# A change to a kernel

A Trainium2 kernel in raw Bass. Each change is traced through the code before it is run; then its result is given, and at the end why.

## The inputs

From the reference program:

~~~python
D_MODEL = 1024
BATCH = 1
SEQ = 256
DEPTH = 1
CHUNK = 64
EPS = 1e-6
NEG_BIG = -1e30
HG_HEADS = 8
HG_DK = 128
HG_DV = 128
HG_QK = HG_HEADS * HG_DK
HG_W = HG_HEADS * HG_DV
ML_HEADS = 4
ML_DQK = 128
ML_DV = 256
ML_CONV = 4
ML_QK = ML_HEADS * ML_DQK
ML_W = ML_HEADS * ML_DV
MB_HEADS = 16
MB_P = 64
MB_GROUPS = 4
MB_N = 128
MB_CONV = 4
MB_W = MB_HEADS * MB_P
MB_CONV_DIM = MB_W + 2 * MB_GROUPS * MB_N
D_FF = 2816
FFN_CONV = 3
N_BRANCH = 3
IN_SPLITS = (HG_QK, HG_QK, HG_W, HG_W,
             2 * ML_QK, ML_W, 2 * ML_HEADS, ML_W,
             MB_W, MB_CONV_DIM, MB_HEADS,
             N_BRANCH * D_MODEL)
N_IN = sum(IN_SPLITS)
DEPTH_2 = 2
GRID_W = 64
CTX_LEN = 256
A_WIDTH = D_MODEL // 4
A_GROUPS = 4
A_GDIM = A_WIDTH // A_GROUPS
CHUNK_2 = 128
B_HEAD_DIM = 64
B_HEADS = (D_MODEL // 2) // B_HEAD_DIM
B_KV_HEADS = B_HEADS // 4
B_WIDTH = B_HEADS * B_HEAD_DIM
WINDOW = 128
BLOCK = 128
C_V_DIM = 64
C_QK_DIM = C_V_DIM // 2
C_HEADS = (D_MODEL // 4) // C_V_DIM
def setup_inputs(seed=0):
    out = dict(first_inputs(seed))
    for name, value in second_inputs(seed + 1).items():
        if name != "x":
            out[name + "_2"] = value
    return out
def setup_inputs(seed=0):
    import zlib
    import numpy as np
    out = dict(_drawn_inputs(seed))
    spreads = {}
    factors = {'hg_norm_g': 3.815,
     'ml_conv_b': 8.0,
     'ml_norm_g': 4.073,
     'mb_conv_b': 4.33,
     'ffn_conv_b': 4.489,
     'b_ada_2': 4.096,
     'norm1_g_2': 8.0,
     'norm2_g_2': 8.0,
     'a_bs_2': 8.0,
     'b_qnorm_2': 8.0,
     'b_knorm_2': 8.0,
     'b_sink_2': 8.0,
     'c_qnorm_2': 8.0,
     'c_knorm_2': 8.0,
     'c_lam_2': 8.0,
     'c_subln_2': 64.0,
     'conv_b_2': 8.0}
    for name, (base, spread) in spreads.items():
        noise = np.random.default_rng([zlib.crc32(name.encode()), seed]).standard_normal(out[name].shape)
        drawn = base * np.exp(spread * noise) if base else spread * noise
        out[name] = jnp.asarray(drawn.astype(out[name].dtype))
    for name, factor in factors.items():
        out[name] = (out[name] * factor).astype(out[name].dtype)
    return out
~~~

## The kernel

This version passes the check below. Parts that the changes do not touch are left out, as marked.

~~~python
from contextlib import ExitStack, contextmanager
import numpy as np
import concourse.bass as bass
from concourse import mybir
F32 = mybir.dt.float32
F32R = mybir.dt.float32r
U8 = mybir.dt.uint8
ALU = mybir.AluOpType
ACT = mybir.ActivationFunctionType
AX = mybir.AxisListType
P = 128
D = 1024
DT = D // P
S = 256
# ... lines 15 to 20 left out
FFT = FF // P
N_ADA = 6 * DT
RING = 3
UNIT = 256
SLOT = DT * UNIT
FFH = FFT // 2
BANK = 512
LEVELS = [64, 32, 16, 8, 4, 2, 1]
LAYERS = 2
ARENA = 16896
HYBRID = 16640 + DT * 80
class Signal:
    def __init__(self, handle):
        self.handle, self.base, self.total = handle, 0, 0
    def one(self):
        self.total += 1
        return self.handle, 1
    def dma(self):
        self.total += 16
        return self.handle, 16
    def at(self, n):
        return self.handle, self.base + n
SECTIONS = (("q", 4), ("f", 4), ("v", 4), ("g", 4), ("ml_v", 4), ("ml_qk", 4), ("xbc", 8), ("ml_o", 4), ("gate0", 4),
            ("br_hg", 4), ("z", 4), ("gate1", 4), ("br_ml", 4), ("gate2", 4), ("br_mb", 4), ("out", 4))
PLACES = [(name, u) for name, n in SECTIONS for u in range(n)]
UNITS = len(PLACES)
START = {name: PLACES.index((name, 0)) for name, _ in SECTIONS}
# ... lines 48 to 53 stand in the diff
        self.psum = ctx.enter_context(nc.psum_tensor("acc_psum", [P, 8, BANK], F32))
        self.ring = self.sbuf("ring", [P, RING, SLOT])
        self.loaded = [self.sig(f"weights_loaded_{i}") for i in range(RING)]
        self.high, self.low = (self.sbuf(n, [P, 2, SLOT], F32R) for n in ("w_high", "w_low"))
        self.high_ready = self.sig("weights_high_ready")
        self.low_ready = {e: self.sig(f"weights_low_ready_{e}") for e in ("pool", "dve")}
        self.stream = []
        self.released = self.sides = 0
        self.taken = 0
    def sbuf(self, name, shape, dt=F32):
        return self.ctx.enter_context(self.nc.sbuf_tensor(name + "_sb", shape, dt))
    def sig(self, name):
        if name not in self.signals:
            self.signals[name] = Signal(self.ctx.enter_context(self.nc.semaphore(name)))
        return self.signals[name]
# ... lines 69 to 78 left out
    def wait_loaded(self, eng, c):
        eng.wait_ge(self.loaded[c % RING].handle, 16 * (c // RING + 1))
    def place(self, g):
        split = [c for c, (_, y) in enumerate(self.stream) if y]
        return split[g] if g < len(split) else None
# ... lines 84 to 110 left out
    def release(self, sp, g, side=None):
        c1 = self.place(g)
        c1 = len(self.stream) - 1 if c1 is None else c1
        for c in range(self.released, c1 + 1):
            if self.stream[c][1]:
                handle, before = self.low_parts(c)
                sp.wait_ge(handle, before + 2)
            else:
                self.sides += 1
                sp.wait_ge(*side.multiplied.at(self.sides))
            self.load(sp, c + RING)
        self.released = c1 + 1
# ... lines 123 to 137 left out
class Modulation:
    GROUPS = 4
    RESULTS = UNIT
    def __init__(self, core, cond, select, bias, result, sums):
        self.core, self.cond, self.select, self.bias, self.result, self.sums = core, cond, select, bias, result, sums
        self.taken = 0
        self.multiplied, self.copied, self.summed = (core.sig(n) for n in ("mod_multiplied", "mod_copied", "mod_summed"))
    def multiply(self, pe, n, c):
        core, slot = self.core, self.core.ring[:, c % RING, :].rearrange("p (k n) -> p k n", k=DT)
# ... lines 147 to 155 left out
        mm.then_inc(*self.multiplied.one())
    def copy(self, dve, n):
        dve.wait_ge(*self.multiplied.at(n + 1))
        if n >= 2:
            dve.wait_ge(*self.summed.at(n - 1))
        self.core.nc.vector.tensor_copy(self.sums[:, n % 2, :], self.core.psum[:, 7, 0:UNIT]).then_inc(*self.copied.one())
    def reduce(self, pe, n, m):
        core = self.core
        pe.wait_ge(*self.copied.at(n + 1))
        for j in range(UNIT // P):
            o = self.RESULTS + 2 * (UNIT // P * m + j)
            mm = core.nc.tensor.matmul(core.psum[:, 7, o:o + 2], self.sums[:, n % 2, j * P:(j + 1) * P],
                                       self.select, start=True, stop=True, skip_group_check=True)
        mm.then_inc(*self.summed.one())
    def read(self, dve, count, m0, n):
        nc = self.core.nc
        dve.wait_ge(*self.summed.at(count))
# ... lines 173 to 178 stand in the diff
        self.cols = slice(s * S, (s + 1) * S)
    def pair(self, p):
        return self.squares[:, p, :].rearrange("p (a b) -> p a b", a=2)
    def v(self, t):
        return self.squares[:, t // 2, t % 2 * S:(t % 2 + 1) * S]
class TokenNorm:
    def __init__(self, core, name, X, H, streams, ident, bank):
        self.core, self.X, self.H, self.streams, self.ident, self.bank = core, X, H, streams, ident, bank
        self.n = 2 * len(streams)
        self.tokens = core.norm_tokens[:, (4 if name == "context" else 0):][:, 0:self.n]
        self.squared, self.summed, self.rooted, self.turned, self.spread_out = (core.sig(f"{name}_norm_{n}") for n in (
            "squared", "summed", "rooted", "turned", "spread"))
        self.valued, self.highed, self.lowed = ([core.sig(f"{name}_norm_{n}_{k}") for k in range(len(streams))] for n in (
            "valued", "high_ready", "low_ready"))
        self.owners = [st for st in streams if st.own]
        self.before = {id(x): x.total for x in [self.squared, self.summed, self.rooted, self.turned, self.spread_out]
                       + self.valued + self.highed + self.lowed}
    def at(self, signal, n):
        return signal.handle, self.before[id(signal)] + n
    def square(self, act, p):
        for st in self.owners:
            self.core.nc.scalar.activation(st.pair(p), self.X[:, 2 * p:2 * p + 2, st.cols], ACT.Square).then_inc(*self.squared.one())
    def sums(self, pe, p):
        core = self.core
# ... lines 203 to 215 left out
        core = self.core
# ... lines 217 to 222 left out
        core, per = self.core, self.n // len(biases)
        act.wait_ge(*self.at(self.summed, 1))
        for i, bias in enumerate(biases):
# ... lines 226 to 232 left out
        core = self.core
# ... lines 234 to 240 left out
    def value(self, dve, t, k=0):
# ... lines 242 to 287 left out
class NormBehind(Hook):
    def __init__(self, norm, written, pairs):
        self.norm, self.written, self.pairs = norm, written, pairs
    def pe(self, pe, n):
        if n - 1 in self.pairs:
            self.norm.sums(pe, self.pairs[n - 1])
    def act(self, act, n):
        if n - 1 in self.pairs:
            p = self.pairs[n - 1]
            act.wait_ge(*self.written.at(2 * p + 2))
            self.norm.square(act, p)
class ContextAhead(Hook):
    def __init__(self, norm, eps):
        self.norm, self.eps = norm, eps
# ... lines 302 to 306 left out
    def act(self, act, n):
        if n == 1:
            act.wait_ge(self.norm.core.sig("context_ready").handle, 16)
# ... lines 310 to 316 left out
    def dve(self, dve, link, n):
        if n == 6:
            self.norm.reciprocal(dve)
        if 9 <= n < 13:
            for t in (2 * n - 18, 2 * n - 17):
                self.norm.value(dve, t)
        if 10 <= n < 14:
# ... lines 324 to 331 stand in the diff
        if n == 2:
            lamc = self.core.lam
            act.wait_ge(*self.steps.at(1))
            self.core.nc.scalar.activation(lamc[:, 0:2], lamc[:, 0:2], ACT.Exp).then_inc(*self.steps.one())
    def dve(self, dve, link, n):
        core, nc, pv, lamc, scratch = self.core, self.core.nc, self.pv, self.core.lam, self.core.lam[:, 4:]
        if n == 1:
            lp = pv(f"lam{self.i}", 4)
            for m in range(2):
# ... lines 341 to 347 stand in the diff
                link(nc.vector.tensor_tensor(gains[:, half], gains[:, half], gcol, ALU.mult))
            if self.i == 0:
# ... lines 350 to 358 left out
class Store(Hook):
    def __init__(self, core, out, X, written):
        self.core, self.out, self.X, self.written, self.stored = core, out, X, written, core.sig("output_stored")
    def sp(self, sp, t):
        sp.wait_ge(*self.written.at(t + 1))
        sp.dma_start(self.out[t * P:(t + 1) * P, :], self.X[:, t, 0:S]).then_inc(*self.stored.dma())
class BranchNorm:
    def __init__(self, core, b, src, gain, gate, roots, per_root, Y):
        self.core, self.b, self.src, self.gain, self.gate, self.roots, self.per, self.Y = core, b, src, gain, gate, roots, per_root, Y
        self.root0 = (0, 4, 6)[b]
        self.squared, self.summed, self.rooted, self.valued, self.high, self.low = (core.sig("branch_" + n) for n in (
            "squared", "summed", "rooted", "valued", "high_ready", "low_ready"))
# ... lines 371 to 412 left out
    at, n = {}, 0
    for name, w in items:
        at[name] = (n, w)
# ... lines 416 to 427 left out
CON_AT, CON_N = pack_columns(CONS)
LEV_N = (len(LEVELS) + 1) * P
def build(nc, a, out):
    with ExitStack() as ctx:
        core = Core(nc, ctx)
        sb, sig = core.sbuf, core.sig
        par = sb("par", [P, PAR_N])
        con = sb("con", [P, CON_N])
        X = sb("X", [P, DT, 2 * S])
        H = tuple(sb(n, [P, DT, 2 * S], F32R) for n in ("h_high", "h_low"))
        core.ones = sb("ones", [P, P])
        core.eps = sb("eps", [P, 4 + LAYERS])
        core.norm_sq = sb("norm_sq", [P, 4, 512])
        core.norm_rt = sb("norm_rt", [P, 2048])
        core.norm_tokens = sb("norm_tokens", [P, 8])
# ... lines 443 to 449 stand in the diff
        core.mod_gains = sb("mod_gains", [P, 2, DT, 2])
        core.lam = sb("lam", [P, 4 + 64])
        def pr(name, i=0, n=1):
            o = PAR_AT[name][0] + i
            return par[:, o:o + n]
        def pv(name, a_):
            o, w = PAR_AT[name]
            return par[:, o:o + w].rearrange("p (a b) -> p a b", a=a_)
        def cn(name, i=0, n=None):
            o, w = CON_AT[name]
            return con[:, o + i:o + i + (w if n is None else n)]
        def view(o, a_, b_):
            assert o + a_ * b_ <= HYBRID, (o, a_, b_)
            return core.arena[:, o:o + a_ * b_].rearrange("p (a b) -> p a b", a=a_)
        ident = cn("ident")
        causal = cn("causal")
        stream, counts = core.stream, [0, 0]
# ... lines 467 to 473 stand in the diff
                stream.append((a[name][n], low if i else first))
                if i in rides:
                    modulation_slot()
        w_in_at = {"q": 0, "f": 4, "v": 8, "g": 12, "ml_qk": 16, "ml_v": 20, "ml_o": 24, "z": 28, "xbc": 32,
                   "gate0": 40, "gate1": 44, "gate2": 48}
# ... lines 479 to 496 stand in the diff
        assert counts == [NM, NM]
        with nc.Block() as core.block:
# ... lines 499 to 501 left out
            def _(sp):
                for half in range(2):
                    sp.dma_start(X[:, 4 * half:4 * half + 4, 0:S], a["x"].rearrange("(k p) t -> p k t", p=P)[:, 4 * half:4 * half + 4, :])\
                        .then_inc(*x_ready[half].dma())
                o_, w_ = CON_AT["ident"]
                sp.dma_start(con[:, o_:o_ + w_], a["con"][:, o_:o_ + w_]).then_inc(*sig("identity_ready").dma())
                core.load(sp, 0)
                sp.dma_start(par[:, :], a["par"]).then_inc(*par_ready.dma())
            @core.block.vector
            def _(dve):
# ... lines 512 to 515 left out
                nc.vector.memset(cond[:, :, :], 0.0).then_inc(*const_set.one())
            @contextmanager
            def arena(name):
# ... lines 519 to 528 stand in the diff
                ctx = Stream(1, lambda t: gains[:, 0, t, 1:2], shift(1), core.norm_sq)
                if i == 0:
                    own = Stream(0, lambda t: core.first_gain[:, t:t + 1], shift(0), rt, core.first_weight)
                    return (TokenNorm(core, "stream", X, H, [own, Stream(0, None, None, rt, own=False)], ident, 6),
                            TokenNorm(core, "context", X, H, [ctx], ident, 7))
                return TokenNorm(core, "stream", X, H, [ctx, Stream(0, lambda t: gains[:, 0, t, 0:1], shift(0), rt)], ident, 6), None
            written = sig("proj_bank_free")
            xnorm, cnorm = norms_of(0)
# ... lines 537 to 541 left out
            for i in range(LAYERS):
                last = i == LAYERS - 1
                T = S if last else 2 * S
                def residual(part):
                    def f(n_, ps):
                        for s_ in range(T // S):
                            ins = nc.vector.scalar_tensor_tensor(X[:, n_, s_ * S:(s_ + 1) * S], ps[:, s_ * S:(s_ + 1) * S],
                                                                 adaM[i][:, part * DT + n_, s_:s_ + 1], X[:, n_, s_ * S:(s_ + 1) * S],
# ... lines 550 to 577 stand in the diff
    Y = tuple(p[:, :, S:2 * S] for p in H)
    spare = X[:, :, S:2 * S]
# ... lines 580 to 598 left out
    rt = core.norm_rt
# ... lines 600 to 602 left out
    products = {1: flat(f)}
    at = 0
    for L in (2, 4, 8, 16, 32, 64):
        products[L] = core.norm_sq[:, :, :].rearrange("p a b -> p (a b)")[:, at:at + W8 // L]
# ... lines 607 to 612 left out
    par_ready, const_set, con_ready, cond_ready = (sig(n) for n in (
# ... lines 614 to 622 left out
        return sum(1 for i in range(n) if by_dve(i) == dve)
    def unit_read(n):
        return (dve_read if by_dve(n) else act_read).at(reads_before(n + 1, by_dve(n)))
    def section_read(name):
        n = START[name] + sum(1 for s, _ in PLACES if s == name) - 1
# ... lines 628 to 636 stand in the diff
        "hg_scores_ready", "hg_scores_read", "hg_q_ready", "hg_k_ready", "hg_block_products_ready", "hg_out_ready"))
# ... lines 638 to 666 left out
    def hg_queries(dve, n, h4):
        L = levels[n]
# ... lines 669 to 672 left out
        half = L // 2
        if half > 1:
            dve.wait_ge(*tot.at(4 * (n - 2) + h4 - 3))
        at, by = blocks(q, h4, half, 1), total(half, h4, 0)
# ... lines 677 to 681 left out
        half = levels[n] // 2
        if half > 1:
            dve.wait_ge(*tot.at(4 * (n - 2) + h4 - 3))
        at = blocks(k, h4, half, 0)
# ... lines 686 to 835 left out
    tr, trr, cb, cbr = sig("mb_x_turned"), sig("mb_x_read"), sig("mb_cb_ready"), sig("mb_cb_read")
# ... lines 837 to 922 left out
        ins = nc.vector.scalar_tensor_tensor(ytmp, xbc[:, XS + j, :], pr("mb_d", j), psum[:, 5 + j % 2, 0:S], ALU.mult, ALU.add)
# ... lines 924 to 926 left out
    with core.phase() as block:
        @block.sync
        def _(sp):
            for c in range(1, RING):
                core.load(sp, c)
# ... lines 932 to 938 stand in the diff
            sp.wait_ge(*ml.low.at(8))
            sp.dma_start(X[:, :, S:2 * S], a["ctx"].rearrange("(k p) t -> p k t", p=P)).then_inc(*sig("context_ready").dma())
            sp.wait_ge(core.sig("constants_ready").handle, 16)
        @block.tensor
        def _(pe):
            def operand(name, u, kk):
# ... lines 945 to 953 left out
            def unit(n):
# ... lines 955 to 959 left out
                for a_ in range(2 * DT):
# ... lines 961 to 968 left out
                    else:
                        mm = product(nc, ps, [p[:, kk, j * P:(j + 1) * P] for p in w], [p[:, kk, 0:S] for p in x],
# ... lines 971 to 986 stand in the diff
            norm1.spread(pe)
            for n in range(UNITS):
                if n == 1:
                    pe.wait_ge(con_ready.handle, 16)
# ... lines 991 to 1021 left out
                        mb.sums(pe, p, 3 if n == 53 else 4)
# ... lines 1023 to 1029 stand in the diff
            def high(n):
                if n >= 2:
# ... lines 1032 to 1067 left out
            def conv_silu(n):
# ... lines 1069 to 1078 left out
                nc.scalar.activation(dst, conv_tmp[:, s:s + 2, :], ACT.Silu).then_inc(*conv_read.one())
            act.wait_ge(*const_set.at(1))
            nc.scalar.activation(norm1.tokens, core.eps[:, 0:2], ACT.Sqrt)
            for p in range(DT // 2):
                if p % 2 == 0:
                    act.wait_ge(x_ready[p // 2].handle, 16)
                norm1.square(act, p)
            core.split_high(act, 0)
# ... lines 1087 to 1093 stand in the diff
                if n >= 1:
                    evict(n - 1)
# ... lines 1096 to 1152 left out
        def _(dve):
# ... lines 1154 to 1174 left out
            def evict(n):
# ... lines 1176 to 1184 left out
                if name == "out":
                    nc.vector.tensor_tensor(X[:, here, 0:S], ps, X[:, here, 0:S], ALU.add).then_inc(*dve_read.one())
# ... lines 1187 to 1192 left out
                tmp = gated_tmp.rearrange("p (a b) -> p a b", a=2)
# ... lines 1194 to 1206 left out
            dve.wait_ge(par_ready.handle, 16)
            norm1.parts(dve)
# ... lines 1209 to 1220 stand in the diff
                if n < UNITS:
                    low(n + 1)
# ... lines 1223 to 1229 stand in the diff
                    nc.vector.tensor_copy(lv, lv_in).then_inc(*mk_kept.one())
                    dve.wait_ge(*mk_kept.at(2))
# ... lines 1232 to 1269 left out
                if START["out"] >= n > START["br_mb"]:
                    u = n - 1 - START["br_mb"]
                    dve.wait_ge(*mixed_high.at(u + 1))
# ... lines 1273 to 1294 stand in the diff
            for n in range(units):
                w = core.parts(g0 + n, DT, UNIT)
                for j in range(2):
                    i = 2 * n + j
                    if i >= len(banks):
                        pe.wait_ge(*free.at(i - len(banks) + 1))
                    else:
                        for handle, value in first_use.get(banks[i], ()):
                            pe.wait_ge(handle, value)
                    for at, k in enumerate(order if i == 0 else range(DT)):
                        if j == 0:
                            core.wait_parts(pe, g0 + n, k, DT)
                        if i == 0:
                            operand(pe, k)
# ... lines 1309 to 1322 stand in the diff
            for n in range(units):
# ... lines 1324 to 1329 stand in the diff
        @block.gpsimd
        def _(pool):
# ... lines 1332 to 1334 left out
        def _(dve):
            for n in range(units):
                core.split_low(dve, g0 + n + 1, "dve")
# ... lines 1338 to 1348 stand in the diff
    n = FFT if seg == 1 else FFH
    with (nc.sbuf_tensor(f"u_high{tag}", [P, n, T], F32R) as uh, nc.sbuf_tensor(f"u_low{tag}", [P, n, T], F32R) as ul,
          nc.sbuf_tensor(f"u_filtered{tag}", [P, 4, T], F32) as tmp):
        def conv3(link, ch, o, ps):
            t = o.rearrange("p (s t) -> p s t", s=seg)
            pp = ps[:, 0:T].rearrange("p (s t) -> p s t", s=seg)
            for k in [k for k in range(3) if k != lead]:
                d = lead - k
                a, b = (t[:, :, d:S], pp[:, :, 0:S - d]) if d > 0 else (t[:, :, 0:S + d], pp[:, :, -d:S])
# ... lines 1358 to 1376 stand in the diff
    g0 = core.taken
    core.taken += n_units
    def bank(i):
        return psum[:, banks[i % len(banks)], :]
# ... lines 1381 to 1387 stand in the diff
                w = core.parts(g0 + n, DT, UNIT)
                together = norm is not None and n == 0
                for a_ in range(2 * DT):
                    k, j = (a_ // 2, a_ % 2) if together else (a_ % DT, a_ // DT)
                    i = 2 * n + j
                    if k == 0 and i >= len(banks):
                        pe.wait_ge(*free.at(i - len(banks) + 1))
                    elif k == 0:
                        for handle, value in first_use.get(banks[i], ()):
                            pe.wait_ge(handle, value)
                    if j == 0:
                        core.wait_parts(pe, g0 + n, k, DT)
# ... lines 1400 to 1406 left out
        def _(dve):
            link = linker(dve, core.sig("dve_chain"))
            def multiply(n):
                dve.wait_ge(*sil.at(n + 1))
                g = tmp[:, 2 * (n % 2), :]
                link(nc.vector.tensor_tensor(g, g, tmp[:, 2 * (n % 2) + 1, :], ALU.mult))
                dve.sem_inc(*prod.one())
# ... lines 1414 to 1422 left out
            for n in range(n_units + 1):
                if n:
                    convolve(n - 1, 1)
                if n < n_units:
# ... lines 1427 to 1432 stand in the diff
        def _(act):
# ... lines 1434 to 1443 left out
            act.wait_ge(*done_before.at(0))
# ... lines 1445 to 1466 left out
def down(core, u, T, both, banks, first_use, residual, hooks, side, rides):
# ... lines 1468 to 1470 left out
    units = per * DT
    kept = per * FFH
    g0 = core.taken
    core.taken += units
    m0 = 0
    if side:
        m0 = side.taken
# ... lines 1478 to 1480 left out
    with core.phase() as block:
        @block.sync
        def _(sp):
# ... lines 1484 to 1488 left out
        def _(pe):
            for n in range(units):
                t, h = n // per, n % per
                w = core.parts(g0 + n, FFH, P)
                if h == 0 and t >= len(banks):
                    pe.wait_ge(*free.at(t - len(banks) + 1))
                elif h == 0:
                    for handle, value in first_use.get(banks[t], ()):
                        pe.wait_ge(handle, value)
                for k in range(FFH):
                    core.wait_parts(pe, g0 + n, k, FFH)
                    if t == 0:
                        pe.wait_ge(*lo.at(FFH * h + k + 1 - kept))
# ... lines 1502 to 1517 stand in the diff
                t, h = n // per, n % per
# ... lines 1519 to 1528 left out
        def _(pool):
# ... lines 1530 to 1532 left out
        def _(dve):
            link = linker(dve, core.sig("dve_chain"))
            for n in range(units):
                t, h = n // per, n % per
                core.split_low(dve, g0 + n + 1, "dve")
                if h == per - 1:
# ... lines 1539 to 1549 stand in the diff
    lam_init = 0.8 - 0.6 * float(np.exp(-0.3 * i))
    NT, NQ = 4, 2 if last else 4
    T = NQ * P
    ORDER = (6, 5, 7, 4, 2, 3, 1, 0)
    if last:
        HU = [(6, 1), (6, 0), (5, 0), (7, 1), (7, 0), (4, 1), (4, 0), (2, 0), (3, 0), (1, 0), (0, 0)]
    else:
        HU = [(6, 1), (5, 1), (6, 0), (5, 0)] + [(u, half) for u in (7, 4, 2, 3, 1, 0) for half in (1, 0)]
# ... lines 1558 to 1562 left out
    g0 = core.taken
    core.taken += len(ORDER)
    NC = 4 * NQ
    GAP = 3 if last else 2
    B0 = NC + GAP
    units = [("C", t, h) for t in range(NQ) for h in range(4)] + [None] * GAP + [("B", t, h) for t in range(NQ) for h in range(4)]
# ... lines 1569 to 1573 left out
        return sum(1 for x in units[:u] if x)
# ... lines 1575 to 1577 left out
    at = 0
# ... lines 1579 to 1607 left out
    tmp, sq = r2[:, 0:1024], r2[:, 1024:2048].rearrange("p (a b) -> p a b", a=2)
# ... lines 1609 to 1623 left out
        return sum(1 for u, _ in HU[:s] if u in SQUARED)
# ... lines 1625 to 1629 left out
        return sum(2 if two_turns(x) else 1 for x in range(u) if units[x])
    def keys(u):
        return (0, 512) if long(u) else (S, S)
    SIDE = [("mix", 0), ("mix", 1)] + [("cat", j) for j in (0, 1, 6, 7, 2, 3, 4, 5)]
# ... lines 1634 to 2160 left out
    banks = (2, 3, 4, 5, 0, 1)
    reads = {b: [exr.at(0)] for b in (2, 3, 4, 5)} | {b: [su_read.at(0)] for b in (0, 1)}
    order = [j for what, j in SIDE if what == "cat"]
# ... lines 2164 to 2166 left out
def constants():
    con = {}
# ... lines 2169 to 2176 left out
    for name, w in (("b", 64), ("c", 32)):
        nf = w // 4
        row, col = np.repeat(np.arange(S // 64), 64), np.tile(np.arange(64), S // 64)
# ... lines 2180 to 2190 left out
    return np.concatenate([con[n] for n, _ in CONS], axis=1), lev.reshape(P, -1)
# ... lines 2192 to 2194 left out
def units_of(w, cols=UNIT):
    w = np.asarray(w)
    w = w.reshape(-1, w.shape[-2], w.shape[-1])
    L, K, N = w.shape
    w = w.reshape(L, K // P, P, N // cols, cols).transpose(0, 3, 2, 1, 4)
    return np.ascontiguousarray(w).reshape(L * (N // cols), P, -1)
def paired(w):
# ... lines 2202 to 2207 stand in the diff
def lay_out(i):
    w_in = np.asarray(i["w_in"])[0]
# ... lines 2210 to 2213 left out
    rows = lambda v: np.broadcast_to(np.asarray(v).reshape(1, -1), (P, np.asarray(v).size))
# ... lines 2215 to 2236 left out
    con, lev = constants()
    return {
        "x": np.asarray(i["x"])[0].T, "ctx": np.asarray(i["ctx_2"])[0].T,
        "par": np.concatenate([p[n] for n, _ in PARS], axis=1), "con": con, "levels": lev,
        "w_gates": small_w.reshape(DT, P, 80).transpose(1, 0, 2).reshape(P, -1),
# ... lines 2242 to 2248 stand in the diff
    import concourse.bacc as bacc
    from concourse.bass_utils import run_bass_kernel_spmd
# ... lines 2251 to 2260 left out
~~~

## The check

Each version is built for the chip and then run in the instruction-level simulator with its race detector on. The run must end, and the outputs must be finite and agree with the reference within bounds. A version can fail by a data race, a semaphore race, a deadlock, NaN or inf, wrong values, a read of memory that it has not written, or a refusal by the build. The simulator fills memory that was never written with NaN and refuses most reads of bytes that still belong to an earlier tile. The race detector takes semaphore waits and drains, with what follows from them, as order. Queue order serves between TensorE's matmuls and transposes, except in the row-tile case below; on another engine it does not order a compute instruction's write after an earlier compute instruction's read, whatever the distance. It also counts as data races, when nothing orders them, two engines on one PSUM bank and 32-partition quadrant, reads included; two matmuls from different row tiles of one tiling mode into one bank and quadrant; and two Pool instructions in which different Q7 cores both read or both write the same 16 partitions, the cores being counted from each operand's start partition. A wait on an engine's compute instruction covers its earlier compute instructions. Most reads of SBUF or PSUM bytes last written under another tensor's name are refused, padding included.

## Change 1, to the kernel above

~~~diff
--- before.py
+++ after.py
@@ -48,6 +48,9 @@
 BY_DVE = ("ml_qk", "xbc", "br_hg", "br_ml", "br_mb", "out")
 LOW_BY_POOL = ("q", "f", "ml_qk", "xbc")
 BANKS = 3
+RIDES = tuple(range(1, 2 * (N_ADA * P // UNIT), 2))
+ROW_RIDES = {"out": (1, 2, 3), "up0": (4, 6, 8), "down0": tuple(range(DT)), "up1": (2, 4, 6, 8), "down1": tuple(range(6))}
+assert sum(len(v) for v in ROW_RIDES.values()) == N_ADA * P // UNIT
 class Core:
     def __init__(self, nc, ctx):
         self.nc, self.ctx, self.signals = nc, ctx, {}
@@ -173,6 +176,24 @@
         t0, t1 = UNIT // P * m0, UNIT // P * (m0 + n)
         ps = self.core.psum[:, 7, self.RESULTS + 2 * t0:self.RESULTS + 2 * t1].rearrange("p (t s) -> p t s", s=2)
         return nc.vector.tensor_tensor(self.result[:, t0:t1, :], ps, self.bias[:, t0:t1, :].broadcast_to([P, t1 - t0, 2]), ALU.add)
+class RowModulation:
+    def __init__(self, core, bias, result):
+        self.core, self.bias, self.result = core, bias, result
+        self.taken = 0
+        self.multiplied, self.rows_ready, self.rows_in = (core.sig(n) for n in ("rows_multiplied", "cond_rows_ready", "cond_rows_loaded"))
+    def dot(self, dve, n, c):
+        core, slot = self.core, self.core.ring[:, c % RING, :].rearrange("p (j k) -> p j k", j=2)
+        core.wait_loaded(dve, c)
+        if n == 0:
+            dve.wait_ge(*self.rows_ready.at(1))
+        else:
+            dve.wait_ge(self.multiplied.handle, n)
+        for s in range(2):
+            for j in range(2):
+                t, row = 2 * n + j, slot[:, j, :]
+                ins = core.nc.vector.tensor_tensor_reduce(row if s else self.products[:, j, :], row, self.rows[:, s, :], 1.0,
+                                                          self.bias[:, t, 0:1], ALU.mult, ALU.add, self.result[:, t, s:s + 1])
+        ins.then_inc(*self.multiplied.one())
 class Stream:
     def __init__(self, s, gain, shift, squares, weights=None, own=True):
         self.s, self.gain, self.shift, self.squares, self.weights, self.own = s, gain, shift, squares, weights, own
@@ -324,8 +345,8 @@
             for t in (2 * n - 20, 2 * n - 19):
                 self.norm.low(dve, t)
 class AttentionAhead(Hook):
-    def __init__(self, core, i, adaM, pv):
-        self.core, self.i, self.adaM, self.pv = core, i, adaM, pv
+    def __init__(self, core, i, adaM, pv, rows=None):
+        self.core, self.i, self.adaM, self.pv, self.rows = core, i, adaM, pv, rows
         self.lam_init = 0.8 - 0.6 * float(np.exp(-0.3 * i))
         self.steps = core.sig("lambda_steps")
     def act(self, act, n):
@@ -341,7 +362,10 @@
                 link(nc.vector.tensor_tensor(scratch[:, 32 * m:32 * m + 32], lp[:, 2 * m, :], lp[:, 2 * m + 1, :], ALU.mult))
                 link(nc.vector.tensor_reduce(lamc[:, m:m + 1], scratch[:, 32 * m:32 * m + 32], AX.X, ALU.add))
             dve.sem_inc(*self.steps.one())
+        if n == (1 if self.i == 0 else 6):
             gains = core.mod_gains
+            if self.rows:
+                dve.wait_ge(*self.rows.multiplied.at(6))
             for half, (name, part) in enumerate(((f"norm1_{self.i}", 1), (f"norm2_{self.i}", 4))):
                 gcol = pv(name, DT).broadcast_to([P, DT, 2])
                 link(nc.vector.tensor_scalar(gains[:, half], self.adaM[:, part * DT:(part + 1) * DT, :], 1.0, None, ALU.add))
@@ -443,7 +467,7 @@
         core.first_gain, core.first_weight = (sb(n, [P, DT])[:, :] for n in ("first_gain", "first_weight"))
         adaM = [sb(f"modulation{i}", [P, N_ADA, 2]) for i in range(LAYERS)]
         cond = sb("cond", [P, DT, 32])
-        mod_sums = core.mod_sums = sb("mod_sums", [P, 2, 2, UNIT])
+        mod_sums = core.mod_sums = sb("mod_sums", [P, 2, UNIT])
         select = sb("select", [P, 2])
         small = sb("small", [P, 64])
         core.gate_columns = sb("gate_columns", [P, ST, 3, MB_H])
@@ -467,7 +491,7 @@
         NM = N_ADA * P // UNIT
         def modulation_slot():
             layer = 0 if counts[0] < NM else 1
-            stream.append((a["w_ada_2"][NM * layer + counts[layer]], None))
+            stream.append(((a["w_ada_2"], a["w_ada_rows"])[layer][counts[layer]], None))
             counts[layer] += 1
         def add(name, idx, low, first, rides=()):
             for i, n in enumerate(idx):
@@ -479,18 +503,18 @@
         for n, (name, u) in enumerate(PLACES):
             src = a["w_in"][w_in_at[name] + u] if name in w_in_at else a["w_" + name][u]
             stream.append((src, "pool" if name in LOW_BY_POOL else "dve"))
-            if n % 2:
+            if n in RIDES:
                 modulation_slot()
         add("w_up", range(FFT), "dve", "dve")
         add("w_down", range(2 * DT), "pool", "dve")
         for i in range(LAYERS):
             add("w_in_2", [8 * i + n for n in (6, 5, 7, 4, 2, 3, 1, 0)], "dve", "pool")
-            add("w_out_2", range(4 * i, 4 * i + 4), "pool", "dve", range(4) if i == 0 else ())
+            add("w_out_2", range(4 * i, 4 * i + 4), "pool", "dve", ROW_RIDES["out"] if i == 0 else ())
             up0, down0 = FFT * i, 2 * DT * i
             if i < LAYERS - 1:
                 for half in range(2):
-                    add("w_up_2", range(up0 + FFH * half, up0 + FFH * (half + 1)), "dve", "pool")
-                    add("w_down_2", range(down0 + half, down0 + 2 * DT, 2), "pool", "dve", (1, 3) if half else range(DT))
+                    add("w_up_2", range(up0 + FFH * half, up0 + FFH * (half + 1)), "dve", "pool", ROW_RIDES[f"up{half}"])
+                    add("w_down_2", range(down0 + half, down0 + 2 * DT, 2), "pool", "dve", ROW_RIDES[f"down{half}"])
             else:
                 add("w_up_2", range(up0, up0 + FFT), "dve", "pool")
                 add("w_down_2", range(down0, down0 + 2 * DT), "pool", "dve")
@@ -519,10 +543,11 @@
                 with nc.sbuf_tensor(name, [P, HYBRID], F32) as core.arena:
                     yield
                 core.arena = None
-            mods = [Modulation(core, cond, select[:, :], pv(f"b_ada{i}", N_ADA), adaM[i], mod_sums[:, :, 0, :]) for i in range(LAYERS)]
+            mod = Modulation(core, cond, select[:, :], pv("b_ada0", N_ADA), adaM[0], mod_sums)
+            rows = RowModulation(core, pv("b_ada1", N_ADA), adaM[1])
             norm2 = TokenNorm(core, "second", X, H, [Stream(0, lambda t: pr("norm2", t), None, core.norm_sq)], ident, 3)
             with arena("arena_hybrid"):
-                hybrid_block(core, a, X, H, pr, pv, cn, con, view, ident, causal, small, mods, norm2)
+                hybrid_block(core, a, X, H, pr, pv, cn, con, view, ident, causal, small, mod, norm2)
             def norms_of(i):
                 gains, rt = core.mod_gains, core.norm_rt[:, :].rearrange("p (a b) -> p a b", a=4)
                 shift = lambda s_: lambda t: adaM[i][:, t, s_:s_ + 1]
@@ -550,28 +575,32 @@
                                                                  ALU.mult, ALU.add)
                         return ins
                     return f
-                side = None if last else mods[1]
+                side = None if last else rows
                 with arena(f"arena_attention{i}"):
                     joined = attention_layer(core, a, i, X, H, pr, pv, cn, view, ident, small, adaM[i], xnorm,
                                              [written.at(n) for n in (-3, -2)])
-                gains, rt = core.mod_gains, core.norm_rt[:, :].rearrange("p (a b) -> p a b", a=4)
-                streams = [Stream(s_, lambda t, s_=s_: gains[:, 1, t, s_:s_ + 1], lambda t, s_=s_: adaM[i][:, 3 * DT + t, s_:s_ + 1],
-                                  (core.norm_sq, rt)[s_]) for s_ in range(T // S)]
-                norm2 = TokenNorm(core, "second", X, H, streams, ident, 6)
-                out_projection(core, H, T, *joined, residual(2), norm2, core.eps[:, 0:1], side)
-                if last:
-                    store = Store(core, out, X, written)
-                    hooks = [[store]]
-                else:
-                    xnorm, _ = norms_of(i + 1)
-                    hooks = [[], [NormBehind(xnorm, written, {2 * p + 1: p for p in range(4)}), AttentionAhead(core, i + 1, adaM[i + 1], pv)]]
-                feed_forward(core, f"2_{i}", X, H, T, norm2, lambda k, t: pr(f"cw{i}", k * 44 + t), lambda t: pr(f"cb{i}", t), 1, residual(5),
-                             (2, 3, 4, 5, 0, 1, 7, 6), {b: [written.at(n)] for b, n in ((2, -1), (3, 0), (4, -5), (5, -4), (0, -3), (1, -2))},
-                             sig("proj_acc_ready"), (2, 3, 4, 5, 0, 1), hooks, side)
+                with ExitStack() as held:
+                    gains, rt = core.mod_gains, core.norm_rt[:, :].rearrange("p (a b) -> p a b", a=4)
+                    streams = [Stream(s_, lambda t, s_=s_: gains[:, 1, t, s_:s_ + 1], lambda t, s_=s_: adaM[i][:, 3 * DT + t, s_:s_ + 1],
+                                      (core.norm_sq, rt)[s_]) for s_ in range(T // S)]
+                    norm2 = TokenNorm(core, "second", X, H, streams, ident, 6)
+                    if side:
+                        rows.rows, rows.products = (held.enter_context(nc.sbuf_tensor(n, [P, 2, D], F32)) for n in (
+                            "cond_rows", "mod_products"))
+                    out_projection(core, a, H, T, *joined, residual(2), norm2, core.eps[:, 0:1], side)
+                    if last:
+                        store = Store(core, out, X, written)
+                        hooks = [[store]]
+                    else:
+                        xnorm, _ = norms_of(i + 1)
+                        hooks = [[], [NormBehind(xnorm, written, {2 * p + 1: p for p in range(4)}), AttentionAhead(core, i + 1, adaM[i + 1], pv, rows)]]
+                    feed_forward(core, f"2_{i}", X, H, T, norm2, lambda k, t: pr(f"cw{i}", k * 44 + t), lambda t: pr(f"cb{i}", t), 1, residual(5),
+                                 (2, 3, 4, 5, 0, 1, 7, 6), {b: [written.at(n)] for b, n in ((2, -1), (3, 0), (4, -5), (5, -4), (0, -3), (1, -2))},
+                                 sig("proj_acc_ready"), (2, 3, 4, 5, 0, 1), hooks, side)
             @core.block.sync
             def _(sp):
                 sp.wait_ge(store.stored.handle, 16 * DT)
-def hybrid_block(core, a, X, H, pr, pv, cn, con, view, ident, causal, small, mods, norm2):
+def hybrid_block(core, a, X, H, pr, pv, cn, con, view, ident, causal, small, mod, norm2):
     nc, sig, psum = core.nc, core.sig, core.psum
     W8 = DT * S
     flat = lambda t: t.rearrange("p a b -> p (a b)")
@@ -628,9 +657,7 @@
         return unit_read(n)
     def conv_at(n):
         return sum(1 for i in range(n) if PLACES[i][0] in ("ml_qk", "xbc"))
-    rides = list(range(1, UNITS, 2))
     NM = N_ADA * P // UNIT
-    first_read = sig("mod_first_read")
     GROUPS, GW = 4, W8 // 4
     levels = [0] + LEVELS[::-1] + [P]
     prod, put, qd, kd, tot, oacc = (sig(n) for n in (
@@ -932,7 +959,7 @@
             sp.dma_start(con[:, P:], a["con"][:, P:]).then_inc(*con_ready.dma())
             sp.dma_start(lv_in, a["levels"]).then_inc(*mk_ready.dma())
             sp.dma_start(flat(wg), a["w_gates"]).then_inc(*wg_ready.dma())
-            core.release(sp, UNITS, mods[0])
+            core.release(sp, UNITS, mod)
             for half in range(2):
                 sp.wait_ge(x_ready[half].handle, 16)
             sp.wait_ge(par_ready.handle, 16)
@@ -971,16 +998,13 @@
                                      kk == 0 and not (by_part and j), kk == DT - 1 and not (by_part and j == 0))
                 mm.then_inc(*done.one())
             def modulation(n):
-                if n in rides:
-                    r = rides.index(n)
+                if n in RIDES:
+                    r = RIDES.index(n)
                     if r == 0:
                         pe.wait_ge(*cond_ready.at(1))
-                    if r == NM:
-                        pe.wait_ge(*first_read.at(1))
-                    mods[r // NM].multiply(pe, r, core.place(n) + 1)
-                elif n - 1 in rides:
-                    r = rides.index(n - 1)
-                    mods[r // NM].reduce(pe, r, r % NM)
+                    mod.multiply(pe, r, core.place(n) + 1)
+                elif n - 1 in RIDES:
+                    mod.reduce(pe, RIDES.index(n - 1), RIDES.index(n - 1))
             pe.wait_ge(*const_set.at(1))
             norm1.folded_sums(pe, folded)
             pe.wait_ge(identity.handle, 16)
@@ -1023,7 +1047,6 @@
                 if n > START["out"]:
                     norm2.sums(pe, n - 1 - START["out"])
             norm2.sums(pe, DT // 2 - 1)
-            mods[1].reduce(pe, len(rides) - 1, len(rides) - 1 - NM)
             norm2.spread(pe)
         @block.scalar
         def _(act):
@@ -1087,7 +1110,7 @@
             norm1.root(act, core.eps[:, 0:1])
             norm1.highs(act)
             act.wait_ge(par_ready.handle, 16)
-            nc.scalar.activation(mods[0].cond[:, :, 0:2], pv("cond", DT), ACT.Silu).then_inc(*cond_ready.one())
+            nc.scalar.activation(mod.cond[:, :, 0:2], pv("cond", DT), ACT.Silu).then_inc(*cond_ready.one())
             for n in range(UNITS + 1):
                 if n < UNITS:
                     high(n + 1)
@@ -1209,12 +1232,11 @@
             for n in range(UNITS + 1):
                 if n == 1:
                     dve.wait_ge(con_ready.handle, 16)
-                    nc.vector.tensor_reduce(mods[0].select, cn("ident").rearrange("p (g s) -> p s g", g=4)[:, 0:2, :], AX.X, ALU.add)
+                    nc.vector.tensor_reduce(mod.select, cn("ident").rearrange("p (g s) -> p s g", g=4)[:, 0:2, :], AX.X, ALU.add)
                 if n >= 1:
                     evict(n - 1)
-                if n - 1 in rides:
-                    r = rides.index(n - 1)
-                    mods[r // NM].copy(dve, r)
+                if n - 1 in RIDES:
+                    mod.copy(dve, RIDES.index(n - 1))
                 steps = list(hg_steps(n - 1))
                 for i in steps[:1]:
                     hg_step(dve, i)
@@ -1223,7 +1245,7 @@
                 for i in steps[1:]:
                     hg_step(dve, i)
                 if n == 2 * NM + 1:
-                    mods[0].read(dve, NM, 0, NM).then_inc(*first_read.one())
+                    mod.read(dve, NM, 0, NM)
                 if n == 4:
                     nc.vector.memset(flat(attn), 0.0).then_inc(*mk_kept.one())
                     dve.wait_ge(*mk_ready.at(16))
@@ -1273,22 +1295,24 @@
                     nc.vector.tensor_tensor(H[1][:, 2 * u:2 * u + 2, 0:S], mixed[:, 2 * u:2 * u + 2, :],
                                             H[0][:, 2 * u:2 * u + 2, 0:S].bitcast(F32), ALU.subtract).then_inc(*mixed_low.one())
             norm2.reciprocal(dve)
-            mods[1].read(dve, len(rides), 0, len(rides) - NM)
     core.taken = UNITS
-    mods[0].taken, mods[1].taken = NM, len(rides) - NM
-def out_projection(core, H, T, operand, order, banks, first_use, residual, norm, eps, side):
+def out_projection(core, a, H, T, operand, order, banks, first_use, residual, norm, eps, side):
     nc, units = core.nc, 4
     acc, free = core.sig("proj_acc_ready"), core.sig("proj_bank_free")
     g0 = core.taken
     core.taken += units
-    m0 = 0
+    rides = ROW_RIDES["out"] if side else ()
     if side:
         m0 = side.taken
-        side.taken += units
+        side.taken += len(rides)
     behind = NormBehind(norm, free, {n: n for n in range(units)})
     with core.phase() as block:
         @block.sync
         def _(sp):
+            if side:
+                for handle, value in first_use[0]:
+                    sp.wait_ge(handle, value)
+                sp.dma_start(side.rows[:, :, :].rearrange("p a b -> p (a b)"), a["cond_rows"]).then_inc(*side.rows_in.dma())
             core.release(sp, g0 + units, side)
         @block.tensor
         def _(pe):
@@ -1309,14 +1333,8 @@
                         mm = product(nc, core.psum[:, banks[i % len(banks)], 0:T], [p[:, k, j * P:(j + 1) * P] for p in w],
                                      [p[:, k, 0:T] for p in H], at == 0, at == DT - 1)
                     mm.then_inc(*acc.one())
-                if side:
-                    if n >= 1:
-                        side.reduce(pe, n - 1, m0 + n - 1)
-                    side.multiply(pe, n, core.place(g0 + n) + 1)
                 behind.pe(pe, n)
             behind.pe(pe, units)
-            if side:
-                side.reduce(pe, units - 1, m0 + units - 1)
             norm.spread(pe)
         @block.scalar
         def _(act):
@@ -1324,6 +1342,9 @@
                 if n >= 1:
                     act.wait_ge(*acc.at(2 * n))
                 core.split_high(act, g0 + n + 1)
+                if side and n == 0:
+                    act.wait_ge(side.rows_in.handle, 16)
+                    core.nc.scalar.activation(side.rows[:, :, :], side.rows[:, :, :], ACT.Silu).then_inc(*side.rows_ready.one())
                 behind.act(act, n)
             behind.act(act, units)
             norm.root(act, eps)
@@ -1338,11 +1359,9 @@
                 for i in (2 * n, 2 * n + 1):
                     dve.wait_ge(*acc.at(i + 1))
                     residual(i, core.psum[:, banks[i % len(banks)], :]).then_inc(*free.one())
-                if side:
-                    side.copy(dve, n)
+                if n in rides:
+                    side.dot(dve, m0 + rides.index(n), core.place(g0 + n) + 1)
             norm.reciprocal(dve)
-            if side:
-                side.read(dve, units, m0, units)
 def feed_forward(core, tag, X, H, T, norm, cw, cb, lead, residual, up_banks, first_use, done_before, down_banks, hooks, side=None):
     nc = core.nc
     seg = T // S
@@ -1358,19 +1377,22 @@
                 link(nc.vector.scalar_tensor_tensor(a, b, cw(k, ch), a, ALU.mult, ALU.add))
         for p, first in enumerate(range(0, FFT, n)):
             up(core, H, T, first, n, lambda ch: (cw(lead, ch), cb(ch)), conv3, tmp, uh, ul, None if p else norm,
-               up_banks, first_use, done_before)
+               up_banks, first_use, done_before, side, ROW_RIDES[f"up{p}"] if side else ())
             free = core.sig("up_bank_free")
             tiles = 2 * n
             last = {b: max(i for i in range(tiles) if up_banks[i % len(up_banks)] == b) for b in up_banks}
             first_use = {b: [free.at(last[b] + 1 - tiles)] for b in up_banks}
             down(core, (uh, ul), T, seg == 1, down_banks, first_use, residual, hooks[p], side,
-                 () if not side else (1, 3) if p else tuple(range(DT)))
+                 ROW_RIDES[f"down{p}"] if side else ())
             written = core.sig("proj_bank_free")
             lastd = {b: max(i for i in range(DT) if down_banks[i % len(down_banks)] == b) for b in down_banks}
             first_use = {b: [written.at(lastd[b] + 1 - DT)] for b in down_banks}
             done_before = core.sig("proj_acc_ready")
-def up(core, H, T, first, n_units, lead_tap, conv3, tmp, uh, ul, norm, banks, first_use, done_before):
+def up(core, H, T, first, n_units, lead_tap, conv3, tmp, uh, ul, norm, banks, first_use, done_before, side=None, rides=()):
     nc, psum = core.nc, core.psum
+    if side:
+        m0 = side.taken
+        side.taken += len(rides)
     acc, free = core.sig("up_acc_ready"), core.sig("up_bank_free")
     tap, filt, sil, prod, hi, lo = (core.sig(n) for n in (
         "up_first_tap", "up_filtered", "up_silu_ready", "up_product_ready", "up_high_ready", "up_low_ready"))
@@ -1381,7 +1403,7 @@
     with core.phase() as block:
         @block.sync
         def _(sp):
-            core.release(sp, g0 + n_units)
+            core.release(sp, g0 + n_units, side)
         @block.tensor
         def _(pe):
             for n in range(n_units):
@@ -1427,6 +1449,8 @@
                     core.split_low(dve, g0 + n + 1, "dve")
                 if n:
                     multiply(n - 1)
+                if n in rides:
+                    side.dot(dve, m0 + rides.index(n), core.place(g0 + n) + 1)
                 if n < n_units:
                     convolve(n, 0)
         @block.scalar
@@ -1502,16 +1526,10 @@
                     mm = product(nc, bank(t)[:, 0:T], [p[:, k, :] for p in w], [p[:, FFH * h + k, 0:T] for p in u],
                                  h == 0 and k == 0, h == per - 1 and k == FFH - 1)
                 mm.then_inc(*(acc if h == per - 1 else past).one())
-                if n in rides:
-                    if rides.index(n) >= 1:
-                        side.reduce(pe, rides.index(n) - 1, m0 + rides.index(n) - 1)
-                    side.multiply(pe, rides.index(n), core.place(g0 + n) + 1)
                 for hook in hooks:
                     hook.pe(pe, n)
             for hook in hooks:
                 hook.pe(pe, units)
-            if rides:
-                side.reduce(pe, len(rides) - 1, m0 + len(rides) - 1)
         @block.scalar
         def _(act):
             for n in range(units):
@@ -1539,11 +1557,9 @@
                     dve.wait_ge(*acc.at(t + 1))
                     residual(t, bank(t)).then_inc(*free.one())
                 if n in rides:
-                    side.copy(dve, rides.index(n))
+                    side.dot(dve, m0 + rides.index(n), core.place(g0 + n) + 1)
                 for hook in hooks:
                     hook.dve(dve, link, n)
-            if rides:
-                side.read(dve, len(rides), m0, len(rides))
 def attention_layer(core, a, i, X, H, pr, pv, cn, view, ident, small, adaM, norm, banks_read):
     nc, sig, psum = core.nc, core.sig, core.psum
     last = i == LAYERS - 1
@@ -2202,6 +2218,9 @@
     w = np.asarray(w)
     w = w.reshape(-1, D, 2, FFT, P).transpose(0, 1, 3, 2, 4)
     return units_of(np.ascontiguousarray(w).reshape(-1, D, 2 * FF))
+def rows_of(w):
+    w = np.asarray(w).T.reshape(-1, 2, P, D).transpose(0, 2, 1, 3)
+    return np.ascontiguousarray(w).reshape(-1, P, 2 * D)
 def halved(w):
     w = np.asarray(w).reshape(-1, 2, FFH, P, DT, P).transpose(0, 4, 1, 3, 2, 5)
     return np.ascontiguousarray(w).reshape(-1, P, FFH * P)
@@ -2242,7 +2261,8 @@
         "a_ws": np.asarray(i["a_ws_2"]).transpose(0, 3, 1, 2).reshape(LAYERS, P, -1),
         "w_in": units_of(big), "w_br_hg": units_of(i["w_br_hg"]), "w_br_ml": units_of(i["w_br_ml"]),
         "w_br_mb": units_of(i["w_br_mb"]), "w_out": units_of(i["w_out"]), "w_up": paired(i["w_up"]),
-        "w_down": halved(i["w_down"]), "w_ada_2": units_of(i["w_ada_2"]), "w_in_2": units_of(i["w_in_2"]),
+        "w_down": halved(i["w_down"]), "w_ada_2": units_of(np.asarray(i["w_ada_2"])[0]), "w_ada_rows": rows_of(np.asarray(i["w_ada_2"])[1]),
+        "cond_rows": np.broadcast_to(np.concatenate([np.asarray(i["c_2"])[0], np.asarray(i["c_ctx_2"])])[None], (P, 2 * D)), "w_in_2": units_of(i["w_in_2"]),
         "w_out_2": units_of(i["w_out_2"]), "w_up_2": paired(i["w_up_2"]), "w_down_2": halved(i["w_down_2"]),
     }
 def kernel(**inputs):
~~~

### Trace

1. Hunks in order.
- Constants: `RIDES` and `ROW_RIDES`, with an assertion on the summed lengths of `ROW_RIDES`.
- `RowModulation`: DVE dot products over a ring slot. It writes `products`, the ring row and `result`, and uses semaphores `rows_multiplied`, `cond_rows_ready` and `cond_rows_loaded`.
- `AttentionAhead`: takes `rows`; gains are computed at n = 1 for layer 0 and n = 6 for layer 1, after `multiplied.at(6)`.
- `mod_sums` is halved. The stream takes `w_ada_rows` for layer 1, and ride positions change.
- Build: one `mod`, one `rows`; `cond_rows` and `mod_products` are held over the output projection and feed-forward of layer 0.
- Hybrid: only 24 modulation rides, `first_read` removed, the final reduce and read removed.
- `out_projection`, `down`: PE multiply and reduce are replaced by DVE `dot`; `up` gains a DVE `dot`. A DMA and an in-place Silu prepare the condition rows.
- Host: `rows_of`, `cond_rows`, and `w_ada_2` for layer 0 only.

2. Counts. `N_ADA` = 48 and NM = 48*128/256 = 24. `RIDES` is 1, 3, ..., 47, which is 24 entries. `ROW_RIDES` gives 3+3+8+4+6 = 24, so the assertion holds, and `counts` ends at [24, 24] as `assert counts == [NM, NM]` wants. The positions lie inside their loops: out has 4 units, up halves have 11, and down halves have 8.

3. Is the row layout right? `rows_of` transposes to [6144, 1024], reshapes to [24, 2, 128, 1024] and permutes to [24, 128, 2, 1024], giving 2048 columns, the slot width. Row j of unit n on partition p is output (2n+j)*128+p. `t = 2 * n + j` matches, with the bias as a [P, 1] operand. For n = 0, t = 0, 1; n = 12 gives 24, 25; n = 23 gives 46, 47. Values agree.

4. Hybrid rides. At n = 47 PE multiplies ride 23; at n = 48 it reduces it, and DVE has copied at its own n = 48. At n = 49 DVE reads with `summed.at(24)`. The last pair is therefore complete before the read. The dropped `first_read` wait guarded the rides from 24 on, which no longer exist in the hybrid block.

5. Can the ring deadlock? With chunks c, c+1 (side), c+2 (next unit), three slots hold all of them. In `down0` iteration n, GpSimd splits unit n+1 at c+2 and DVE dots c+1. The next `split_low` needs c+4, whose slot is that of c+1, freed by `self.multiplied.one()`. For n = 0 in `out`, no ride occurs; for n = 1, 2, 3 the same order applies. `release` in `up` now receives `side`, so a side chunk there does not meet `None`. The last `down1` ride is at n = 5 and the gain hook runs at n = 6 on `multiplied.at(6)`, where the phase's base should be 18, making 24. No cycle shows.

6. Space. `cond_rows` and `mod_products` take 2*2*1024*4 = 16384 bytes. The feed-forward of layer 0 takes 2*11*512*4 + 4*512*4 = 45056 + 8192 = 53248, total 69632. The hybrid arena is 17280*4 = 69120. The constant set shrinks by 2048 through `mod_sums`, so 69632 - 2048 = 67584 lies below the old hybrid demand. The space suspicion is answered by that subtraction.

7. Condition rows. SP waits for `first_use[0]`, a list keyed by bank 0, and loads [P, 2048]. ACT waits `side.rows_in.handle, 16`, then writes Silu in place and raises `rows_ready`. The first dot waits `self.rows_ready.at(1)`. The DMA overlays bytes that may have been the attention arena; whether `su_read` covers every last arena access is decided in left-out lines, so this stays unresolved.

8. Now the dot itself. The loop is `for s in range(2): for j in range(2)`. The four DVE instructions of one dot are:
- s=0, j=0: reads slot row 0, writes products 0 and result[t, 0].
- s=0, j=1: reads slot row 1, writes products 1.
- s=1, j=0: reads slot row 0, and writes slot row 0, since the output is `row if s else self.products[:, j, :]`.
- s=1, j=1: reads and writes slot row 1.
Does anything order the write of row 0 in the third against the read of row 0 in the first? The waits, `wait_loaded` and `rows_ready` or `multiplied.handle, n`, all stand before the loop. The only increment is `ins.then_inc(*self.multiplied.one())` on the fourth. No wait, drain or `link` lies between the four.

9. Does DVE queue order close it? The Trainium skill's VectorE page warns that its DRAIN does not fence same-engine read-after-write. It does not give a write-after-read rule. The check, however, states that on engines other than TensorE queue order does not order a write after an earlier read, whatever the distance. One instruction between does not help. The same pair repeats with row 1 (second against fourth). Running a first trip (out unit 1, n = 0), a middle one (down0, n = 12) and the last (n = 23) shows the identical missing edge each time.

10. Between dots, `products` is rewritten by n+1, and `dve.wait_ge(self.multiplied.handle, n)` covers that. The ring reload by SP waits for `multiplied` as well. Thus the author ordered everything across dots, while inside one dot the in-place output was left unordered. The in-place read and write of the fourth instruction itself is elementwise at the same addresses and is not the issue.

11. Operand legality: all SBUF operands are fp32 and start at partition 0, so no quadrant trouble arises. The exact signature of `tensor_tensor_reduce`, with a pointer as its initial value, is not shown; a build refusal remains possible but nothing points to it.

12. Weighing: the values, ring and space should hold. The missing order between the s=0 read and the s=1 write of the same ring row occurs on every schedule, at the first dot of the layer 0 output projection. The possible DMA overlay in step 7 would be the same class. The forecast is a data race reported on the ring buffer within DVE.

Verdict before the run: it fails with a data race (chance of passing: 12 in 100).

### Result

The version passed the check. It also gave the right result on a Trainium2 chip.

## Why change 1 passed

A near version failed with a data race:

~~~text
RaceCondition: Single-core race (core 0)
WRITE(mod_products) without proper synchronization with prior op WRITE(mod_products) which is DVE instruction #1116, but this WRITE is only synchronized with DVE instructions through #1107.
[cut]
~~~

From that version to this one:

~~~diff
--- before.py
+++ after.py
@@ -187,9 +187,11 @@
         if n == 0:
             dve.wait_ge(*self.rows_ready.at(1))
-        for j in range(2):
-            for s in range(2):
-                t = 2 * n + j
-                ins = core.nc.vector.tensor_tensor_reduce(self.scratch, slot[:, j, :], self.rows[:, s, :], 1.0, self.bias[:, t, 0:1],
-                                                          ALU.mult, ALU.add, self.result[:, t, s:s + 1])
+        else:
+            dve.wait_ge(self.multiplied.handle, n)
+        for s in range(2):
+            for j in range(2):
+                t, row = 2 * n + j, slot[:, j, :]
+                ins = core.nc.vector.tensor_tensor_reduce(row if s else self.products[:, j, :], row, self.rows[:, s, :], 1.0,
+                                                          self.bias[:, t, 0:1], ALU.mult, ALU.add, self.result[:, t, s:s + 1])
         ins.then_inc(*self.multiplied.one())
 class Stream:
@@ -466,5 +468,5 @@
         adaM = [sb(f"modulation{i}", [P, N_ADA, 2]) for i in range(LAYERS)]
         cond = sb("cond", [P, DT, 32])
-        mod_sums = core.mod_sums = sb("mod_sums", [P, 2, 2, UNIT])
+        mod_sums = core.mod_sums = sb("mod_sums", [P, 2, UNIT])
         select = sb("select", [P, 2])
         small = sb("small", [P, 64])
@@ -542,5 +544,5 @@
                     yield
                 core.arena = None
-            mod = Modulation(core, cond, select[:, :], pv("b_ada0", N_ADA), adaM[0], mod_sums[:, :, 0, :])
+            mod = Modulation(core, cond, select[:, :], pv("b_ada0", N_ADA), adaM[0], mod_sums)
             rows = RowModulation(core, pv("b_ada1", N_ADA), adaM[1])
             norm2 = TokenNorm(core, "second", X, H, [Stream(0, lambda t: pr("norm2", t), None, core.norm_sq)], ident, 3)
@@ -584,7 +586,6 @@
                     norm2 = TokenNorm(core, "second", X, H, streams, ident, 6)
                     if side:
-                        rows.rows, rows.scratch = (held.enter_context(nc.sbuf_tensor(n, shape, F32)) for n, shape in (
-                            ("cond_rows", [P, 2, D]), ("mod_products", [P, D])))
-                        rows.scratch = rows.scratch[:, :]
+                        rows.rows, rows.products = (held.enter_context(nc.sbuf_tensor(n, [P, 2, D], F32)) for n in (
+                            "cond_rows", "mod_products"))
                     out_projection(core, a, H, T, *joined, residual(2), norm2, core.eps[:, 0:1], side)
                     if last:
~~~

The likeliest break is the discarded product tensor of the DVE dot. The near version sent all four outputs of a dot to `self.scratch` and had no wait on `multiplied` between dots. Its message reports a WRITE of `mod_products` against an earlier WRITE, DVE #1116, while order reached only #1107. It does not name the later instruction; likely it is the next write, in the same dot.

Here each dot writes each half of `self.products[:, j, :]` once, at s = 0. At s = 1 the output goes to `row`, a ring half that this same instruction reads. The next dot begins with `dve.wait_ge(self.multiplied.handle, n)`, and the increment on the fourth instruction covers the earlier ones. The same increment lets SP reload the slot. Results go to separate columns.

Two pairs remain: instruction one reads row 0 and instruction three overwrites it, and instructions two and four do the same with row 1. Nothing printed puts a wait between them, and the stated check would count that. The simulator reported none; likely the in-place instruction's own read matters to its bookkeeping, but no message shows this. For the chip, the Trainium skill's TensorE page calls the DVE queue strict FIFO, and its VectorE page describes a pipeline flush between ops but adds that an op that is not held starts earlier, so these pages alone do not settle the pairs. The chip result was right.

The trace in hindsight. The forecast was wrong at steps 8 and 9. They took `row if s else self.products[:, j, :]` as a certain race by applying the write-after-read rule to separate instructions. That rule as worded does support the suspicion, but no race was reported for this in-place form. The trace assumed that the overwriting instruction's own read of exactly `row` changes nothing, and step 10 set that read aside as "not the issue". The printed shape spoke for care: two product halves, each written once, then in-place outputs, a layout that avoids every repeated write to `products` within a dot. Step 12's forecast of a reported data race was too strong while the in-place form was unexamined.

Step 10 did close the repeated `products` writes correctly. Step 7's possible overlay race was not reported in the passing version. Step 11's possible refusal did not occur. The recounts hold: 24 rides, 16384 + 53248 = 69632 bytes, and a final count of 24.

To carry over. When a DVE reduction needs throwaway outputs, check that no two instructions without a wait between them write the same scratch. Judge an in-place output over its own input as a separate case from an overwrite of scratch.
